# A change to a kernel

A Trainium2 kernel in Tile. Each change is traced through the code before it is run; then its result is given, and at the end why.

## The inputs

From the reference program:

~~~python
D_MODEL = 1024
BATCH = 1
SEQ = 4096
DEPTH = 1
D_G = D_MODEL // 4
N_GROUPS = 5
D_MIX = N_GROUPS * D_G
N_SUB = 4
HEAD_DIM = D_G // N_SUB
CONV_A = 3
CONV_D = 31
CHUNK = 128
POOL_WINDOWS = (2, 4, 8, 16)
MEM_LEN = 256
LN_EPS = 1e-5
DEEPNORM_ALPHA = (2.0 * DEPTH) ** 0.25
DEEPNORM_BETA = (8.0 * DEPTH) ** -0.25
SPLIT_SIZES = (D_G, D_G, D_G, D_G, D_G, D_G, D_G, D_G, D_G, D_MIX)
D_IN = sum(SPLIT_SIZES)
SPLIT_OFFSETS = tuple(int(o) for o in np.cumsum(SPLIT_SIZES)[:-1])
kernel_name = "hybrid_parallel_conv_sgu_pool_conformer_memxattn"
_drawn_inputs = setup_inputs
def setup_inputs(seed: int = 0) -> dict:
    key = jax.random.key(seed)
    ks = jax.random.split(key, 20)
    L = DEPTH
    def nrm(k, shape, scale):
        return jax.random.normal(k, shape, jnp.float32) * scale
    return {
        "x": nrm(ks[0], (BATCH, SEQ, D_MODEL), 1.0),
        "mem": nrm(ks[1], (BATCH, MEM_LEN, D_MODEL), 1.0),
        "w_in": nrm(ks[2], (L, D_MODEL, D_IN), D_MODEL ** -0.5),
        "conv_a_w": nrm(ks[3], (L, CONV_A, D_G), CONV_A ** -0.5),
        "sg_ln_g": 1.0 + nrm(ks[4], (L, D_G), 0.05),
        "sg_ln_b": nrm(ks[5], (L, D_G), 0.05),
        "sg_w": nrm(ks[6], (L, N_SUB, CHUNK, CHUNK), CHUNK ** -0.5),
        "sg_b": 1.0 + nrm(ks[7], (L, N_SUB, CHUNK), 0.1),
        "pool_w": nrm(ks[8], (L, N_SUB, HEAD_DIM, HEAD_DIM), HEAD_DIM ** -0.5),
        "pool_scale": 1.0 + nrm(ks[9], (L, D_G), 0.1),
        "cc_dw_w": nrm(ks[10], (L, CONV_D, D_G), CONV_D ** -0.5),
        "cc_dw_b": nrm(ks[11], (L, D_G), 0.02),
        "cc_ln_g": 1.0 + nrm(ks[12], (L, D_G), 0.05),
        "cc_ln_b": nrm(ks[13], (L, D_G), 0.05),
        "cc_pw_w": nrm(ks[14], (L, D_G, D_G), D_G ** -0.5),
        "w_kv": nrm(ks[15], (L, D_MODEL, 2 * D_G), D_MODEL ** -0.5),
        "w_out": nrm(ks[16], (L, D_MIX, D_MODEL), D_MIX ** -0.5 * DEEPNORM_BETA),
        "ln_g": 1.0 + nrm(ks[17], (L, D_MODEL), 0.05),
        "ln_b": nrm(ks[18], (L, D_MODEL), 0.05),
    }
def setup_inputs(seed=0):
    import zlib
    import numpy as np
    out = dict(_drawn_inputs(seed))
    spreads = {}
    factors = {'mem': 4.291,
     'sg_ln_g': 51.263,
     'sg_ln_b': 44.727,
     'sg_b': 33.235,
     'pool_scale': 22.829,
     'cc_dw_b': 8.0,
     'cc_ln_g': 33.556,
     'cc_ln_b': 30.047,
     'w_kv': 4.183}
    for name, (base, spread) in spreads.items():
        noise = np.random.default_rng([zlib.crc32(name.encode()), seed]).standard_normal(out[name].shape)
        drawn = base * np.exp(spread * noise) if base else spread * noise
        out[name] = __import__('jax').numpy.asarray(drawn.astype(out[name].dtype))
    for name, factor in factors.items():
        out[name] = (out[name] * factor).astype(out[name].dtype)
    return out
~~~

## The kernel

This version passes the check below.

~~~python
import math
from contextlib import ExitStack
import numpy as np
import concourse.bass as bass
import concourse.tile as tile
from concourse import mybir
from concourse.masks import make_identity
from concourse._compat import with_exitstack
F32 = mybir.dt.float32
F32R = mybir.dt.float32r
I32 = mybir.dt.int32
AF = mybir.ActivationFunctionType
ALU = mybir.AluOpType
AX = mybir.AxisListType
P = 128
SEQ = 4096
DM = 1024
NK = DM // P
T = 512
NB = SEQ // T
NC4 = T // P
DG = 256
DMIX = 1280
NKO = DMIX // P
EPS = 1e-5
ALPHA = 2.0 ** 0.25
TAPS = 31
HALO = 30
CH = 16
GC0 = math.sqrt(2.0 / math.pi)
GC1 = 0.044715
M_XA, M_BA, M_CA, M_U, M_V, M_XC, M_DA, M_DG, M_Q = (0, 2, 4, 6, 8, 10, 12, 14, 16)
M_GA, M_GB, M_GC, M_GD, M_GE = (18, 20, 22, 24, 26)
@with_exitstack
def trunk(ctx, tc, a, out):
    nc = tc.nc
    cp = ctx.enter_context(tc.tile_pool(name="cp", bufs=1))
    wp = ctx.enter_context(tc.tile_pool(name="wp", bufs=20))
    xp = ctx.enter_context(tc.tile_pool(name="xp", bufs=11))
    rp = ctx.enter_context(tc.tile_pool(name="rp", bufs=3))
    tp = ctx.enter_context(tc.tile_pool(name="tp", bufs=4))
    sp = ctx.enter_context(tc.tile_pool(name="sp", bufs=4))
    pm = ctx.enter_context(tc.tile_pool(name="pm", bufs=4, space=bass.MemoryType.PSUM))
    pa = ctx.enter_context(tc.tile_pool(name="pa", bufs=4, space=bass.MemoryType.PSUM))
    dp = ctx.enter_context(tc.tile_pool(name="dp", bufs=1, space=bass.MemoryType.DRAM))
    uid = [0]
    def nm(s):
        uid[0] += 1
        return f"{s}_{uid[0]}"
    SLOTS = {"din": 4, "acc": 3, "ln": 4, "gd": 4, "th": 2, "c": 6, "k": 7, "q": 2}
    def tt(tag):
        n = T + 32 if tag in ("din", "c") else T
        return tp.tile([P, n], F32, tag=tag, name=nm(tag), bufs=SLOTS[tag])
    def const(shape, src=None, dt=F32):
        t = cp.tile(shape, dt, name=nm("c"), tag=nm("ct"))
        if src is not None:
            nc.sync.dma_start(out=t, in_=src)
        return t
    def bank(pool, tag):
        return pool.tile([P, T], F32, tag=tag, name=nm(tag))
    def split(src, pool, tag):
        shape = list(src.shape)
        hi = pool.tile(shape, F32R, tag=tag, name=nm("hi"))
        lo = pool.tile(shape, F32R, tag=tag, name=nm("lo"))
        split_to(hi, lo, src)
        return hi, lo
    def split_to(hi, lo, src):
        nc.scalar.copy(out=hi, in_=src)
        nc.vector.tensor_tensor(out=lo, in0=src, in1=hi.bitcast(F32), op=ALU.subtract)
    def rstd_of(dst, var, n, eps):
        x = sp.tile([P, n], F32, tag="nx", name=nm("nx"))
        nc.vector.tensor_scalar(out=x, in0=var, scalar1=float(eps), scalar2=None, op0=ALU.add)
        y = sp.tile([P, n], F32, tag="ny", name=nm("ny"))
        nc.vector.tensor_scalar(out=y.bitcast(I32), in0=x.bitcast(I32), scalar1=-0.5, scalar2=float(0x5F3759DF),
                                op0=ALU.mult, op1=ALU.add)
        for it in range(3):
            s = sp.tile([P, n], F32, tag="na", name=nm("na"))
            nc.vector.tensor_tensor(out=s, in0=y, in1=y, op=ALU.mult)
            b = sp.tile([P, n], F32, tag="nb", name=nm("nb"))
            nc.vector.scalar_tensor_tensor(out=b, in0=s, scalar=-0.5, in1=x, op0=ALU.mult, op1=ALU.mult)
            z = dst if it == 2 else sp.tile([P, n], F32, tag="ny", name=nm("ny"))
            nc.vector.scalar_tensor_tensor(out=z, in0=b, scalar=1.5, in1=y, op0=ALU.add, op1=ALU.mult)
            y = z
    def load_w(m):
        raw = rp.tile([P, NK, P], F32, tag="raw", name=nm("wraw"))
        nc.sync.dma_start(out=raw, in_=a["w_in"][m])
        return split(raw, wp, "w")
    def load_x(b):
        his, los = [], []
        for k in range(0, NK, 2):
            raw = rp.tile([P, 2, T], F32, tag="raw", name=nm("xraw"))
            nc.sync.dma_start(out=raw, in_=a["xT"][:, k:k + 2, b * T:(b + 1) * T])
            hi, lo = split(raw, xp, "x")
            his += [hi[:, 0], hi[:, 1]]
            los += [lo[:, 0], lo[:, 1]]
        return his, los
    def inproj(w, x):
        whi, wlo = w
        xhi, xlo = x
        ps = bank(pm, "mm")
        for k in range(NK):
            nc.tensor.matmul(out=ps, lhsT=whi[:, k], rhs=xlo[k], start=(k == 0), stop=False)
            nc.tensor.matmul(out=ps, lhsT=wlo[:, k], rhs=xhi[k], start=False, stop=False)
            nc.tensor.matmul(out=ps, lhsT=whi[:, k], rhs=xhi[k], start=False, stop=(k == NK - 1))
        return ps
    h = [dp.tile([NKO, P, T], F32, tag=f"h{b}", name=f"h{b}") for b in range(NB)]
    ident = const([P, P])
    make_identity(nc, ident)
    def load_first():
        raw = rp.tile([P, NK, P], F32, tag="raw", name=nm("wraw"))
        w = [wp.tile([P, NK, P], F32R, tag="w", name=nm("w")) for _ in range(2)]
        his, los = [], []
        def half(k4):
            sl = slice(k4, k4 + 4)
            nc.sync.dma_start(out=raw[:, sl], in_=a["w_in"][M_DG, :, sl])
            split_to(w[0][:, sl], w[1][:, sl], raw[:, sl])
        half(0)
        for k in range(NK):
            if k == 4:
                half(4)
            if k % 2 == 0:
                hi, lo = (xp.tile([P, 2, T], F32R, tag="x", name=nm("x")) for _ in range(2))
            xr = tt("k" if k < 6 else "q")
            nc.sync.dma_start(out=xr, in_=a["xT"][:, k, :T])
            his.append(hi[:, k % 2])
            los.append(lo[:, k % 2])
            split_to(his[k], los[k], xr)
        return tuple(w), (his, los)
    PH_DA = [M_DG, M_DA, M_DG + 1, M_DA + 1, M_GD, M_GD + 1, M_XA, M_CA, M_BA, M_GA]
    PH_EB = [M_Q, M_V, M_V + 1, M_Q + 1, M_GE, M_U, M_GE + 1, M_U + 1, M_GB, M_GB + 1]
    PH_AC = [M_XA + 1, M_CA + 1, M_BA + 1, M_GA + 1, M_GC, M_GC + 1]
    def start(phase, first=None):
        w0, x = first or (load_w(phase[0]), load_x(0))
        w = {phase[0]: w0}
        for m in phase[1:]:
            w[m] = load_w(m)
        return w, x
    at_start = start(PH_DA, load_first())
    dww = const([P, 2, TAPS], a["dw_w"])
    caw = const([P, 2, 3], a["conv_a"])
    dwb1 = const([P, 2], a["dw_b"])
    dwb = const([P, 2])
    nc.vector.tensor_scalar(out=dwb, in0=dwb1, scalar1=2.0, scalar2=None, op0=ALU.mult)
    dlg = const([P, 2], a["cc_g"])
    dlb = const([P, 2], a["cc_b"])
    wpw = tt("k")[:, :2 * DG].rearrange("p (k n) -> p k n", k=2)
    nc.sync.dma_start(out=wpw, in_=a["pw"])
    cmask = const([P, 2], a["pool_mask"])
    cinv = const([P, 2], a["pool_inv"])
    ccnt = const([P, 2, CH], a["pool_cnt"])
    def pool_weights():
        bd = tt("c")[:, :2 * P].rearrange("p (i c) -> p i c", i=2)
        nc.vector.memset(bd, 0.0)
        for g in range(4):
            i, j = divmod(g, 2)
            nc.sync.dma_start(out=bd[64 * j:64 * j + 64, i, 64 * j:64 * j + 64], in_=a["pool_w"][g])
        sc = tt("c")[:, :DG]
        nc.sync.dma_start(out=sc, in_=a["pool_scale"])
        res = []
        for i in range(2):
            wt = rp.tile([P, NK, P], F32, tag="raw", name=nm("wct"))
            nc.sync.dma_start(out=wt, in_=a["w_cT"][i])
            wf = rp.tile([P, NK, P], F32, tag="raw", name=nm("wcf"))
            for k4 in range(0, NK, 4):
                ps = bank(pa, "ax").rearrange("p (k c) -> p k c", k=4)
                for k in range(4):
                    nc.tensor.matmul(out=ps[:, k], lhsT=wt[:, k4 + k], rhs=bd[:, i], start=True, stop=True)
                nc.vector.tensor_tensor(
                    out=wf[:, k4:k4 + 4], in0=ps,
                    in1=sc[:, None, P * i:P * i + P].broadcast_to([P, 4, P]), op=ALU.mult)
            res.append(split(wf, wp, "w"))
        return res
    halo = {}
    def keep(key, src):
        t = sp.tile([P, src.shape[1]], F32, tag=f"h{key[0]}", name=nm("hl"))
        nc.gpsimd.tensor_copy(out=t, in_=src)
        halo[key] = t
    def begin(b, key, dst):
        if b == 0:
            nc.gpsimd.memset(dst, 0.0)
        else:
            nc.gpsimd.tensor_copy(out=dst, in_=halo[key])
    def d_in(b, i, w, x):
        pg = inproj(w[M_DG + i], x)
        th = tt("th")
        nc.scalar.activation(out=th[:, :T], in_=pg, func=AF.Tanh, scale=0.5)
        pd = inproj(w[M_DA + i], x)
        din = tt("din")
        begin(b, ("d", i), din[:, :HALO])
        nc.vector.scalar_tensor_tensor(out=din[:, HALO:HALO + T], in0=th[:, :T], scalar=1.0, in1=pd,
                                       op0=ALU.add, op1=ALU.mult)
        keep(("d", i), din[:, T:T + HALO])
        return din
    def d_conv(din, i):
        acc = tt("acc")[:, :T]
        nc.scalar.activation(out=acc, in_=din[:, 0:T], func=AF.Identity, bias=dwb[:, i:i + 1],
                             scale=dww[:, i, 0:1])
        for k in range(1, TAPS):
            nc.vector.scalar_tensor_tensor(out=acc, in0=din[:, k:k + T], scalar=dww[:, i, k:k + 1],
                                           in1=acc, op0=ALU.mult, op1=ALU.add)
        return acc
    def gate(ps, tag):
        g = tt(tag)[:, :T]
        nc.scalar.activation(out=g, in_=ps, func=AF.Silu)
        return g
    def pooling(b, i, w, x):
        px = inproj(w[M_XC + i], x)
        xw = tt("c")
        begin(b, ("c", i), xw[:, :CH])
        nc.scalar.copy(out=xw[:, CH:CH + T], in_=px)
        keep(("c", i), xw[:, T:T + CH])
        s = xw
        shifts = (1, 2) if i == 0 else (1, 2, 4, 8)
        need = sum(shifts)
        end = CH + T
        for n, d in enumerate(shifts):
            need -= d
            st = CH - need
            r = tt("c")
            if n == len(shifts) - 1:
                nc.vector.scalar_tensor_tensor(out=r[:, st:end], in0=s[:, st - d:end - d],
                                               scalar=cmask[:, i:i + 1], in1=s[:, st:end],
                                               op0=ALU.mult, op1=ALU.add)
            else:
                nc.vector.tensor_tensor(out=r[:, st:end], in0=s[:, st:end], in1=s[:, st - d:end - d],
                                        op=ALU.add)
            s = r
        y = tt("c")[:, :T]
        nc.vector.scalar_tensor_tensor(out=y, in0=s[:, CH:end], scalar=cinv[:, i:i + 1],
                                       in1=xw[:, CH:end], op0=ALU.mult, op1=ALU.subtract)
        if b == 0:
            q = tt("c")
            nc.vector.tensor_tensor(out=q[:, :CH], in0=s[:, CH:2 * CH], in1=ccnt[:, i], op=ALU.mult)
            nc.vector.tensor_tensor(out=y[:, :CH], in0=q[:, :CH], in1=xw[:, CH:2 * CH], op=ALU.subtract)
        g = gate(inproj(w[M_GC + i], x), "c")
        nc.vector.tensor_tensor(out=y, in0=y, in1=g, op=ALU.mult)
        nc.sync.dma_start(out=h[b][4 + i], in_=y)
    def stats(toks):
        mv = sp.tile([P, NC4, 2], F32, tag="mv", name=nm("mv"))
        for c in range(NC4):
            st = sp.tile([P, 6], F32, tag="st", name=nm("st"))
            nc.vector.bn_stats(out=st, in_=toks[c])
            nc.vector.bn_aggr(out=mv[:, c], in_=st)
        rs = sp.tile([P, NC4], F32, tag="rs", name=nm("rs"))
        rstd_of(rs, mv[:, :, 1], NC4, 4.0 * EPS)
        return mv, rs
    def token_norm(srcs):
        toks = []
        for c2 in range(2):
            ps = bank(pa, "ax").rearrange("p (c n) -> p c n", c=2)
            for c in range(2):
                for i in range(2):
                    nc.tensor.transpose(out=ps[:, c, P * i:P * i + P],
                                        in_=srcs[i][:, (2 * c2 + c) * P:(2 * c2 + c + 1) * P], identity=ident)
                toks.append(ps[:, c])
        mv, rs = stats(toks)
        nb = sp.tile([P, NC4], F32, tag="nmr", name=nm("nmr"))
        nc.vector.scalar_tensor_tensor(out=nb, in0=mv[:, :, 0], scalar=-1.0, in1=rs, op0=ALU.mult, op1=ALU.mult)
        norms = []
        for c in range(NC4):
            if c % 2 == 0:
                n = tt("ln")[:, :T].rearrange("p (c n) -> p c n", c=2)
            nc.scalar.activation(out=n[:, c % 2], in_=toks[c], func=AF.Identity, bias=nb[:, c:c + 1],
                                 scale=rs[:, c:c + 1])
            norms.append(n[:, c % 2])
        return norms
    def d_out(b, norms, gd):
        zs = []
        for i in range(2):
            ps = bank(pa, "ax")
            for c in range(NC4):
                nc.tensor.transpose(out=ps[:, P * c:P * c + P], in_=norms[c][:, P * i:P * i + P],
                                    identity=ident)
            z = tt("ln")[:, :T]
            nc.scalar.activation(out=z, in_=ps, func=AF.Silu, bias=dlb[:, i:i + 1], scale=dlg[:, i:i + 1])
            zs.append(z)
        for i in range(2):
            ps = bank(pa, "ax")
            for k in range(2):
                nc.tensor.matmul(out=ps, lhsT=wpw[:, k, P * i:P * i + P], rhs=zs[k], start=(k == 0), stop=(k == 1))
            y = tt("ln")[:, :T]
            nc.vector.tensor_tensor(out=y, in0=ps, in1=gd[i], op=ALU.mult)
            nc.sync.dma_start(out=h[b][6 + i], in_=y)
    sgg = const([P, 2])
    def setup_eb():
        k1, k2 = ([tt("k").rearrange("p (j m) -> p j m", j=2).bitcast(F32R) for _ in range(2)] for _ in range(2))
        vm = tt("k")[:, :T].rearrange("p (i m) -> p i m", i=2)
        wT = tt("k")[:, :T].rearrange("p (h t) -> p h t", h=4)
        sgc = tt("k")[:, :DG].rearrange("p (i t) -> p i t", i=2)
        pk = [bank(pa, "ax") for _ in range(2)]
        pv = [bank(pa, "ax") for _ in range(2)]
        for k in range(NK):
            wk = tt("c")[:, :T]
            nc.sync.dma_start(out=wk, in_=a["w_kv"][k])
            mt = tt("c")[:, :256]
            nc.sync.dma_start(out=mt, in_=a["memT"][k])
            for i in range(2):
                nc.tensor.matmul(out=pk[i][:, :256], lhsT=wk[:, P * i:P * i + P], rhs=mt,
                                 start=(k == 0), stop=(k == NK - 1))
                nc.tensor.matmul(out=pv[i][:, :256], lhsT=mt[:, P * i:P * i + P], rhs=wk[:, 256:512],
                                 start=(k == 0), stop=(k == NK - 1))
        for i in range(2):
            nc.vector.memset(k2[i][64:].bitcast(F32), 0.0)
            for j in range(2):
                src = pk[i][64 * j:64 * j + 64, :256]
                for d in (0, 64):
                    nc.scalar.mul(out=k1[i][d:d + 64, j], in_=src, mul=0.125)
                nc.vector.scalar_tensor_tensor(out=k2[i][:64, j], in0=src, scalar=0.125,
                                               in1=k1[i][:64, j].bitcast(F32), op0=ALU.mult, op1=ALU.subtract)
            nc.scalar.mul(out=vm[:, i], in_=pv[i][:, :256], mul=0.5)
        raw = tt("c")[:, :T].rearrange("p (h t) -> p h t", h=4)
        nc.sync.dma_start(out=raw, in_=a["sg_wT"])
        nc.gpsimd.affine_select(out=wT, in_=raw, pattern=[[0, 4], [1, P]], compare_op=ALU.is_ge, fill=0.0,
                                base=0, channel_multiplier=-1)
        g0 = sp.tile([P, 2], F32, tag="g0", name="g0")
        nc.sync.dma_start(out=g0, in_=a["sg_g"])
        nc.vector.tensor_scalar(out=sgg, in0=g0, scalar1=0.25, scalar2=None, op0=ALU.mult)
        bb = tt("c")[:, :DG]
        nc.sync.dma_start(out=bb, in_=a["sg_b_bc"])
        bs = tt("c")[:, :DG].rearrange("p (i t) -> p i t", i=2)
        nc.sync.dma_start(out=bs, in_=a["sg_bs"])
        ps = bank(pa, "ax")
        for i in range(2):
            for j in range(2):
                g = 2 * i + j
                nc.tensor.matmul(out=ps[64 * j:64 * j + 64, P * i:P * i + P], lhsT=bb[:, 64 * g:64 * g + 64],
                                 rhs=wT[:, g], start=True, stop=True)
        s = tt("c")[:, :DG].rearrange("p (i t) -> p i t", i=2)
        nc.vector.tensor_tensor(out=s, in0=ps[:, :DG].rearrange("p (i t) -> p i t", i=2), in1=bs, op=ALU.add)
        nc.vector.tensor_scalar(out=sgc, in0=s, scalar1=0.25, scalar2=None, op0=ALU.mult)
        return (k1, k2), vm, wT, sgc
    def gelu2(ps):
        sq = tt("th")[:, :T]
        nc.scalar.activation(out=sq, in_=ps, func=AF.Square)
        z = tt("th")[:, :T]
        nc.vector.scalar_tensor_tensor(out=z, in0=sq, scalar=1.0 / GC1, in1=ps, op0=ALU.add, op1=ALU.mult)
        t = tt("th")[:, :T]
        nc.scalar.activation(out=t, in_=z, func=AF.Tanh, scale=GC0 * GC1)
        r = tt("din")[:, :T]
        nc.vector.scalar_tensor_tensor(out=r, in0=t, scalar=1.0, in1=ps, op0=ALU.add, op1=ALU.mult)
        return r
    def silu2(ps):
        t = tt("th")[:, :T]
        nc.scalar.activation(out=t, in_=ps, func=AF.Tanh, scale=0.5)
        r = tt("gd")[:, :T]
        nc.vector.scalar_tensor_tensor(out=r, in0=t, scalar=1.0, in1=ps, op0=ALU.add, op1=ALU.mult)
        return r
    def queries(i, w, x):
        pq = inproj(w[M_Q + i], x)
        qs = []
        for j in range(2):
            q = tt("q").bitcast(F32R)
            src = pq[64 * j:64 * j + 64]
            nc.scalar.copy(out=q[:64], in_=src)
            nc.vector.tensor_tensor(out=q[64:], in0=src, in1=q[:64].bitcast(F32), op=ALU.subtract)
            qs.append(q)
        return qs
    def softmax(i, qs, kk):
        pn = [[None] * NC4 for _ in range(2)]
        for c2 in range(2):
            sc = [bank(pa, "ax").rearrange("p (c m) -> p c m", c=2) for _ in range(2)]
            for c in range(2):
                t0 = (2 * c2 + c) * P
                for j in range(2):
                    for r, k in enumerate(kk):
                        nc.tensor.matmul(out=sc[j][:, c], lhsT=qs[j][:, t0:t0 + P], rhs=k[i][:, j],
                                         start=(r == 0), stop=(r == 1))
            for j in range(2):
                mx = sp.tile([P, 2], F32, tag="mx", name=nm("mx"))
                nc.vector.tensor_reduce(out=mx, in_=sc[j], axis=AX.X, op=ALU.max, negate=True)
                e = tt("c")[:, :T].rearrange("p (c m) -> p c m", c=2)
                su = sp.tile([P, 2], F32, tag="su", name=nm("su"))
                for c in range(2):
                    nc.scalar.activation(out=e[:, c], in_=sc[j][:, c], func=AF.Exp, bias=mx[:, c:c + 1],
                                         accum_out=su[:, c:c + 1])
                ri = sp.tile([P, 2], F32, tag="ri", name=nm("ri"))
                nc.vector.reciprocal(out=ri, in_=su)
                for c in range(2):
                    nc.vector.tensor_scalar(out=e[:, c], in0=e[:, c], scalar1=ri[:, c:c + 1], scalar2=None,
                                            op0=ALU.mult)
                    pn[j][2 * c2 + c] = e[:, c]
        return pn
    def values(b, i, pn, vm, w, x):
        po = bank(pa, "ax")
        for j in range(2):
            for mc in range(2):
                pt = bank(pa, "ax")
                for c in range(NC4):
                    nc.tensor.transpose(out=pt[:, P * c:P * c + P], in_=pn[j][c][:, P * mc:P * mc + P],
                                        identity=ident)
                pT = tt("acc")[:, :T]
                nc.scalar.copy(out=pT, in_=pt)
                g = 2 * i + j
                nc.tensor.matmul(out=po[64 * j:64 * j + 64], lhsT=vm[:, mc, 64 * g:64 * g + 64], rhs=pT,
                                 start=(mc == 0), stop=(mc == 1))
        g = silu2(inproj(w[M_GE + i], x))
        y = tt("ln")[:, :T]
        nc.vector.tensor_tensor(out=y, in0=po, in1=g, op=ALU.mult)
        nc.sync.dma_start(out=h[b][8 + i], in_=y)
    def inproj_tok(w, x, c2):
        xhi, xlo = x
        ps = bank(pm, "mm")
        for c in range(2):
            t0 = (2 * c2 + c) * P
            for k in range(NK):
                whi, wlo = w[M_V + k // 4]
                whi, wlo = (v.rearrange("p (k n) m -> p k (n m)", n=2)[:, k % 4] for v in (whi, wlo))
                for l, r in ((xlo, whi), (xhi, wlo), (xhi, whi)):
                    nc.tensor.matmul(out=ps[:, DG * c:DG * c + DG], lhsT=l[k][:, t0:t0 + P], rhs=r,
                                     start=(k == 0 and l is xlo), stop=(k == NK - 1 and l is xhi and r is whi))
        return ps
    def normed(vs):
        mv, rs = stats(vs)
        for c in range(NC4):
            nc.vector.tensor_scalar(out=vs[c], in0=vs[c], scalar1=mv[:, c, 0:1], scalar2=rs[:, c:c + 1],
                                    op0=ALU.subtract, op1=ALU.mult)
        return vs
    def mixing(b, vn, ug, wT, sgc):
        for i in range(2):
            ps = bank(pa, "ax")
            for c in range(NC4):
                for j in range(2):
                    g = 2 * i + j
                    nc.tensor.matmul(out=ps[64 * j:64 * j + 64, P * c:P * c + P],
                                     lhsT=vn[c][:, 64 * g:64 * g + 64], rhs=wT[:, g], start=True, stop=True)
            y = tt("ln")[:, :T]
            nc.vector.scalar_tensor_tensor(
                out=y.rearrange("p (c t) -> p c t", c=NC4), in0=ps.rearrange("p (c t) -> p c t", c=NC4),
                scalar=sgg[:, i:i + 1], in1=sgc[:, i:i + 1].broadcast_to([P, NC4, P]), op0=ALU.mult, op1=ALU.add)
            nc.vector.tensor_tensor(out=y, in0=y, in1=ug[i], op=ALU.mult)
            nc.sync.dma_start(out=h[b][2 + i], in_=y)
    def phase_eb(w, x, consts, ahead):
        kk, vm, wT, sgc = consts
        for b in range(NB):
            vs, us = [], []
            def v_of(c2):
                v = gelu2(inproj_tok(w, x, c2))
                vs.extend([v[:, :DG], v[:, DG:]])
            q0 = queries(0, w, x)
            v_of(0)
            p0 = softmax(0, q0, kk)
            v_of(1)
            vn = normed(vs)
            q1 = queries(1, w, x)
            values(b, 0, p0, vm, w, x)
            p1 = softmax(1, q1, kk)
            us = [gelu2(inproj(w[M_U], x))]
            values(b, 1, p1, vm, w, x)
            us.append(gelu2(inproj(w[M_U + 1], x)))
            ug = []
            for i in range(2):
                g = silu2(inproj(w[M_GB + i], x))
                nc.gpsimd.tensor_tensor(out=g, in0=g, in1=us[i], op=ALU.mult)
                ug.append(g)
            if b < NB - 1:
                x = load_x(b + 1)
            else:
                got = ahead()
            mixing(b, vn, ug, wT, sgc)
        return got
    def short_conv(b, i, w, x):
        xs = tt("c")[:, :T]
        nc.scalar.copy(out=xs, in_=inproj(w[M_XA + i], x))
        pca = inproj(w[M_CA + i], x)
        pr = tt("c")
        begin(b, ("a", i), pr[:, :2])
        nc.vector.tensor_tensor(out=pr[:, 2:2 + T], in0=pca, in1=xs, op=ALU.mult)
        keep(("a", i), pr[:, T:T + 2])
        acc = tt("c")[:, :T]
        nc.scalar.activation(out=acc, in_=pr[:, 0:T], func=AF.Copy, scale=caw[:, i, 0:1])
        for k in (1, 2):
            nc.vector.scalar_tensor_tensor(out=acc, in0=pr[:, k:k + T], scalar=caw[:, i, k:k + 1],
                                           in1=acc, op0=ALU.mult, op1=ALU.add)
        pba = inproj(w[M_BA + i], x)
        y = tt("c")[:, :T]
        nc.vector.tensor_tensor(out=y, in0=pba, in1=acc, op=ALU.mult)
        g = gate(inproj(w[M_GA + i], x), "c")
        nc.vector.tensor_tensor(out=y, in0=y, in1=g, op=ALU.mult)
        nc.sync.dma_start(out=h[b][i], in_=y)
    def phase_da(w, x, ahead):
        tail = None
        for b in range(NB):
            dins = [d_in(b, i, w, x) for i in range(2)]
            if tail is not None:
                norms = token_norm(tail[0])
            gd = [gate(inproj(w[M_GD + i], x), "gd") for i in range(2)]
            short_conv(b, 0, w, x)
            if tail is not None:
                d_out(b - 1, norms, tail[1])
            if b < NB - 1:
                x = load_x(b + 1)
            else:
                got = ahead()
            tail = ([d_conv(dins[i], i) for i in range(2)], gd)
        d_out(NB - 1, token_norm(tail[0]), tail[1])
        return got
    def phase_ac(w, x, ahead):
        for b in range(NB):
            short_conv(b, 1, w, x)
            for i in range(2):
                pooling(b, i, w, x)
            if b < NB - 1:
                x = load_x(b + 1)
            else:
                got = ahead()
        return got
    def load_out():
        wo = []
        for k in range(NKO):
            raw = rp.tile([P, DM], F32, tag="raw", name=nm("woraw"))
            nc.sync.dma_start(out=raw, in_=a["w_out"][k])
            wo.append(split(raw, wp, "w"))
        return wo
    def load_h(b):
        hh = []
        for k in range(0, NKO, 2):
            raw = rp.tile([P, 2, T], F32, tag="raw", name=nm("hraw"))
            nc.sync.dma_start(out=raw, in_=h[b][k:k + 2].rearrange("k p t -> p k t"))
            if k < 4:
                hi, lo = split(raw, xp, "x")
                hh += [(hi[:, 0], lo[:, 0]), (hi[:, 1], lo[:, 1])]
            else:
                for j in range(2):
                    hi, lo = (tt(("din", "ln", "gd")[k // 2 - 2])[:, :T].bitcast(F32R) for _ in range(2))
                    split_to(hi, lo, raw[:, j])
                    hh.append((hi, lo))
        return hh
    def to_eb():
        return *start(PH_EB), setup_eb()
    def to_ac():
        w, x = start(PH_AC)
        w[M_XC], w[M_XC + 1] = pool_weights()
        return w, x
    w, x, consts = phase_da(*at_start, to_eb)
    w, x = phase_eb(w, x, consts, to_ac)
    wo = phase_ac(w, x, load_out)
    lng, lnb = ([tt("k")[:, :T] for _ in range(2)] for _ in range(2))
    for n in range(2):
        nc.sync.dma_start(out=lng[n], in_=a["ln_g"][:, T * n:T * n + T])
        nc.sync.dma_start(out=lnb[n], in_=a["ln_b"][:, T * n:T * n + T])
    hn = load_h(0)
    for b in range(NB):
        hh = hn
        for c in range(NC4):
            r0 = b * T + c * P
            if c == 2 and b < NB - 1:
                hn = load_h(b + 1)
            r = [tt("c")[:, :T] for _ in range(2)]
            for n in range(2):
                nc.sync.dma_start(out=r[n], in_=a["x"][r0:r0 + P, T * n:T * n + T])
            st = sp.tile([P, 2, 6], F32, tag="st2", name=nm("st2"))
            ps = [bank(pm, "mm") for _ in range(2)]
            steps = [(n, k) for k in range(NKO) for n in range(2)]
            if r0 == SEQ - P:
                steps.sort()
            for n, k in steps:
                hi, lo = hh[k]
                whi, wlo = wo[k]
                for l, ww in ((lo, whi), (hi, wlo), (hi, whi)):
                    nc.tensor.matmul(out=ps[n], lhsT=l[:, P * c:P * c + P], rhs=ww[:, T * n:T * n + T],
                                     start=(k == 0 and l is lo), stop=(k == NKO - 1 and ww is whi and l is hi))
            for n in range(2):
                nc.vector.scalar_tensor_tensor(out=r[n], in0=r[n], scalar=ALPHA, in1=ps[n],
                                               op0=ALU.mult, op1=ALU.add)
                nc.vector.bn_stats(out=st[:, n], in_=r[n])
            mv = sp.tile([P, 2], F32, tag="mv2", name=nm("mv2"))
            nc.vector.bn_aggr(out=mv, in_=st)
            rs = sp.tile([P, 1], F32, tag="rs2", name=nm("rs2"))
            rstd_of(rs, mv[:, 1:2], 1, EPS)
            for n in range(2):
                nc.vector.scalar_tensor_tensor(out=r[n], in0=r[n], scalar=mv[:, 0:1], in1=lng[n],
                                               op0=ALU.subtract, op1=ALU.mult)
                nc.vector.scalar_tensor_tensor(out=r[n], in0=r[n], scalar=rs, in1=lnb[n],
                                               op0=ALU.mult, op1=ALU.add)
                nc.sync.dma_start(out=out[r0:r0 + P, T * n:T * n + T], in_=r[n])
def _layout(i):
    c = np.ascontiguousarray
    f = {k: np.asarray(v) for k, v in i.items()}
    def ch(v, n=2):
        return c(v.reshape(n, P).T)
    w_in = f["w_in"][0]
    wt = c(w_in.reshape(NK, P, 28, P).transpose(2, 1, 0, 3))
    wt[M_V:M_V + 2] = w_in[:, M_V * P:M_V * P + DG].reshape(2, 4, P, 2, P).transpose(0, 2, 1, 3, 4).reshape(2, P, NK, P)
    cols = np.arange(P)
    win = np.zeros((2, P), np.int64)
    win[0] = np.where(cols < 64, 2, 4)
    win[1] = np.where(cols < 64, 8, 16)
    t1 = np.arange(1, CH + 1)
    arrays = {
        "x": c(f["x"][0]),
        "xT": c(f["x"][0].T.reshape(NK, P, SEQ).transpose(1, 0, 2)),
        "w_in": wt,
        "w_cT": c(w_in[:, M_XC * P:M_XC * P + DG].T.reshape(2, P, NK, P)),
        "w_out": c(f["w_out"][0].reshape(NKO, P, DM)),
        "w_kv": c(f["w_kv"][0].reshape(NK, P, 512)),
        "memT": c(f["mem"][0].T.reshape(NK, P, 256)),
        "dw_w": c(f["cc_dw_w"][0].T.reshape(2, P, TAPS).transpose(1, 0, 2)),
        "dw_b": ch(f["cc_dw_b"][0]),
        "cc_g": ch(f["cc_ln_g"][0]),
        "cc_b": ch(f["cc_ln_b"][0]),
        "pw": c(f["cc_pw_w"][0].reshape(2, P, DG).transpose(1, 0, 2)),
        "pool_w": c(f["pool_w"][0]),
        "pool_scale": c(np.broadcast_to(f["pool_scale"][0], (P, DG))),
        "pool_mask": c((win > 2 * (1 + 3 * np.arange(2))[:, None]).astype(np.float32).T),
        "pool_inv": c((1.0 / win).astype(np.float32).T),
        "pool_cnt": c((1.0 / np.minimum(t1[None, None, :], win[:, :, None])).astype(np.float32).transpose(1, 0, 2)),
        "sg_wT": c(f["sg_w"][0].transpose(2, 0, 1)),
        "sg_g": ch(f["sg_ln_g"][0]),
        "sg_b_bc": c(np.broadcast_to(f["sg_ln_b"][0], (P, DG))),
        "sg_bs": c(np.repeat(f["sg_b"][0].reshape(2, 2, P).transpose(1, 0, 2), 64, axis=0)),
        "conv_a": c(f["conv_a_w"][0].T.reshape(2, P, 3).transpose(1, 0, 2)),
        "ln_g": c(np.broadcast_to(f["ln_g"][0], (P, DM))),
        "ln_b": c(np.broadcast_to(f["ln_b"][0], (P, DM))),
    }
    return arrays
def kernel(**inputs):
    import concourse.bacc as _bacc
    from concourse.bass_utils import run_bass_kernel_spmd as _run
    nc = _bacc.Bacc("TRN2", target_bir_lowering=False, num_devices=1)
    arrays = {f"in_{k}": v for k, v in _layout(inputs).items()}
    aps = {k[3:]: nc.dram_tensor(k, v.shape, mybir.dt.from_np(v.dtype), kind="ExternalInput").ap()
           for k, v in arrays.items()}
    out = nc.dram_tensor("out", (SEQ, DM), F32, kind="ExternalOutput").ap()
    with tile.TileContext(nc) as tc:
        trunk(tc, aps, out)
    r = _run(nc, [arrays], core_ids=[0])
    return r.results[0]["out"].reshape(1, SEQ, DM)
~~~

## The check

Each version is built for the chip and then run in the instruction-level simulator with its race detector on. The run must end, and the outputs must be finite and agree with the reference within bounds. A version can fail by a data race, a semaphore race, a deadlock, NaN or inf, wrong values, a read of memory that it has not written, or a refusal by the build. The simulator fills memory that was never written with NaN and refuses most reads of bytes that still belong to an earlier tile. Tile gives a tile its slot at its first write; tiles of one tag take their slots in the order in which the code first writes them, while other ready work may be reordered; a deadlock over slots is found when the kernel is built. The race detector takes semaphore waits and drains, with what follows from them, as order. Queue order serves between TensorE's matmuls and transposes, except in the row-tile case below; on another engine it does not order a compute instruction's write after an earlier compute instruction's read, whatever the distance. It also counts as data races, when nothing orders them, two engines on one PSUM bank and 32-partition quadrant, reads included; two matmuls from different row tiles of one tiling mode into one bank and quadrant; and two Pool instructions in which different Q7 cores both read or both write the same 16 partitions, the cores being counted from each operand's start partition. A wait on an engine's compute instruction covers its earlier compute instructions. Most reads of SBUF or PSUM bytes last written under another tensor's name are refused, padding included.

## Change 1, to the kernel above

~~~diff
--- before.py
+++ after.py
@@ -47,7 +47,7 @@
     def nm(s):
         uid[0] += 1
         return f"{s}_{uid[0]}"
-    SLOTS = {"din": 4, "acc": 3, "ln": 4, "gd": 4, "th": 2, "c": 6, "k": 7, "q": 2}
+    SLOTS = {"din": 4, "acc": 3, "ln": 4, "gd": 4, "th": 2, "c": 6, "k": 8, "q": 2}
     def tt(tag):
         n = T + 32 if tag in ("din", "c") else T
         return tp.tile([P, n], F32, tag=tag, name=nm(tag), bufs=SLOTS[tag])
@@ -143,8 +143,10 @@
     nc.vector.tensor_scalar(out=dwb, in0=dwb1, scalar1=2.0, scalar2=None, op0=ALU.mult)
     dlg = const([P, 2], a["cc_g"])
     dlb = const([P, 2], a["cc_b"])
-    wpw = tt("k")[:, :2 * DG].rearrange("p (k n) -> p k n", k=2)
-    nc.sync.dma_start(out=wpw, in_=a["pw"])
+    wpw0, wpw1, wpw2 = (tt("k").rearrange("p (k n) -> p k n", k=2) for _ in range(3))
+    nc.sync.dma_start(out=wpw0, in_=a["pw"])
+    wpw = wpw1.bitcast(F32R), wpw2.bitcast(F32R)
+    split_to(*wpw, wpw0)
     cmask = const([P, 2], a["pool_mask"])
     cinv = const([P, 2], a["pool_inv"])
     ccnt = const([P, 2, CH], a["pool_cnt"])
@@ -273,11 +275,19 @@
                                     identity=ident)
             z = tt("ln")[:, :T]
             nc.scalar.activation(out=z, in_=ps, func=AF.Silu, bias=dlb[:, i:i + 1], scale=dlg[:, i:i + 1])
-            zs.append(z)
+            zhi, zlo = (tt("c")[:, :T].bitcast(F32R) for _ in range(2))
+            nc.scalar.copy(out=zhi, in_=z)
+            nc.gpsimd.tensor_tensor(out=zlo, in0=z, in1=zhi.bitcast(F32), op=ALU.subtract)
+            zs.append((zhi, zlo))
+        whi, wlo = wpw
         for i in range(2):
             ps = bank(pa, "ax")
+            sl = slice(P * i, P * i + P)
             for k in range(2):
-                nc.tensor.matmul(out=ps, lhsT=wpw[:, k, P * i:P * i + P], rhs=zs[k], start=(k == 0), stop=(k == 1))
+                zhi, zlo = zs[k]
+                nc.tensor.matmul(out=ps, lhsT=wlo[:, k, sl], rhs=zhi, start=(k == 0), stop=False)
+                nc.tensor.matmul(out=ps, lhsT=whi[:, k, sl], rhs=zhi, start=False, stop=False)
+                nc.tensor.matmul(out=ps, lhsT=whi[:, k, sl], rhs=zlo, start=False, stop=(k == 1))
             y = tt("ln")[:, :T]
             nc.vector.tensor_tensor(out=y, in0=ps, in1=gd[i], op=ALU.mult)
             nc.sync.dma_start(out=h[b][6 + i], in_=y)
@@ -440,9 +450,9 @@
             v_of(0)
             p0 = softmax(0, q0, kk)
             v_of(1)
-            vn = normed(vs)
             q1 = queries(1, w, x)
             values(b, 0, p0, vm, w, x)
+            vn = normed(vs)
             p1 = softmax(1, q1, kk)
             us = [gelu2(inproj(w[M_U], x))]
             values(b, 1, p1, vm, w, x)
~~~

### Trace

1. The diff, hunk by hunk.
- `SLOTS["k"]` goes from 7 to 8 in pool `tp`, one more 2048-byte slot.
- `wpw` becomes three `k` tiles: `wpw0` (DMA target, F32), and `wpw1`, `wpw2` viewed as F32R and filled by `split_to`.
- `d_out` adds four tiles of tag `c` per call (`zhi`, `zlo` for i = 0, 1), a ScalarE copy and a Pool subtract for each i, and three F32R matmuls per k in place of one F32 matmul, into the same `pa` bank.
- `phase_eb` moves `vn = normed(vs)` to after `queries(1)` and `values(b, 0)`; this touches `din` and small `sp` tiles.

2. Space. Free room is small, so bytes per partition are added, with 32-byte padding.
- `cp`: 512 + 256 (`dww`, 248) + 128 (`ccnt`) + 8 × 32 (`caw`, `dwb1`, `dwb`, `dlg`, `dlb`, `cmask`, `cinv`, `sgg`) = 1152.
- `wp`: 20 × 4096 = 81920. `xp`: 11 × 4096 = 45056. `rp`: 3 × 4096 = 12288.
- `tp`: din 8704, acc 6144, ln 8192, gd 8192, th 4096, c 13056, k 16384, q 4096, total 68864.
- `sp`, four buffers each: `nx`, `ny`, `na`, `nb` 512; the three halo tags (128 + 64 + 32) × 4 = 896; `mv`, `st`, `rs`, `nmr`, `g0`, `mx`, `su`, `ri`, `mv2`, `rs2` 1280; `st2` 256; total 2944.
- The sum is 212224. The Trainium skill's SBUF page gives 224 KiB active less 16 KiB of descriptor scratch, about 212,800 bytes. About 600 bytes remain, so the printed tiles fit, narrowly. Small constants of the builder are not printed.

3. Shapes and dtypes of the weight split. `tt("k")` is [128, 512]; `"p (k n) -> p k n", k=2` gives [128, 2, 256], which matches `a["pw"]`. `split_to(*wpw, wpw0)` writes `hi` by `nc.scalar.copy` and `lo` by a VectorE subtract reading `hi.bitcast(F32)`. All 512 columns of both are written before `d_out` reads `wlo[:, k, sl]` with `sl` 0:128 or 128:256. Nothing unwritten is read.

4. Slots of `k` at the start. `load_first` first-writes six `k` tiles (k < 6). `wpw0` is the seventh and `wpw1` the eighth. `wpw2` is the ninth: does it wait on something that needs it? It needs one `xr` released, and an `xr` is read only by its own `split_to`. That completes without `wpw2`. `wpw0` is released after the split.

5. Slots of `k` in `setup_eb`, called at b = 7 before `d_out(7)`. `wpw1` and `wpw2` are live until `d_out(7)`, leaving 8 − 2 = 6. The first writes go k2/k1 for i = 0 and `vm`, then k2/k1 for i = 1 (five tiles), then `wT` sixth, then `sgc` seventh. `sgc` must therefore wait for the matmuls of `d_out(7)`. The earlier count was 7 − 1 = 6 free, with the same wait, but `d_out` then used no `c` tiles. The new coupling needs its own test.

6. Can `d_out(7)` be starved of `c` slots by the blocked `sgc`? The write `nc.vector.tensor_scalar(out=sgc, in0=s, ...)` keeps `s`, a `c` tile, alive. The other `c` tiles of `setup_eb`:
- The `wk` and `mt` pairs are released by the K-loop matmuls.
- `raw` is released by `affine_select` into `wT`, which has the sixth `k` slot.
- `bb` is released by the four matmuls into `ps`.
- `bs` is released by the add that writes `s`.

So one of six `c` slots is held, and five are free for `zhi0, zlo0, zhi1, zlo1`. The matmuls then run, `wpw1` and `wpw2` are released, and `sgc` follows. The `pa` bank of `ps` is released when `s` is written, so it does not block `token_norm(7)`. The cycle does not form.

7. A middle trip, b = 3. `short_conv(3, 0)` first-writes `xs, pr, acc, y, g` in `c`, and none of its readers depends on `d_out(2)`. `d_out(2)` then takes four slots as those are released. All four stay live until the second k of the second i, and four of six fit. At b = 0 `d_out` is not called. On the last trip `phase_eb` first-writes its `e` tiles after the `z` tiles, so they cannot get ahead of them.

8. The `ln` tag in `d_out`: two `norms` tiles and two `z` tiles fill four slots. The `y` tiles wait for releases. `norms` tiles go free after the transposes, and each `z` after its copy and Pool subtract. No `z` waits on a `y` of the same `d_out`.

9. Is the Pool operation legal? `nc.gpsimd.tensor_tensor(out=zlo, in0=z, in1=zhi.bitcast(F32), ...)` has all operands in SBUF; `z` is the ScalarE result in `ln`, not the bank `ps`. The PSUM page's rule that Pool cannot touch PSUM is kept. Every operand starts at partition 0 with 128 partitions, so each Q7 core stays on its own 16. `zhi` comes from ScalarE and `zlo` goes to TensorE; both are tile dependencies that Tile guards by semaphores. The output type is F32R, which is written rather than relabelled F32 data, so the matmul operand is rounded like the others.

10. Matmul group. For each i, the first matmul has `start=(k == 0)`, five follow with start False, and the last has `stop=(k == 1)`. The bank holds one group of 512 columns, and no other start falls inside it. The sum is wlo·zhi + whi·zhi + whi·zlo over both k. The missing wlo·zlo term is second order, as in `inproj`. With the factors of `cc_ln_g` and `cc_ln_b` near 30, relative error is unchanged by scale. `z` is scaled nowhere else, and `gd[i]` still multiplies once.

11. The moved `normed`. `vs` is complete after `v_of(1)`, with four views in two `din` tiles. Between the old and new place, `queries` and `values` read `q`, `pn`, `vm` and PSUM, never `vs`. `vn` is next read by `mixing`, later. `din` live tiles are two `v`, then two `us`: four slots. Does any tile taken by `values(0)` wait on `normed`? `acc`, `ln`, `gd`, `th` and `pa` do not. In `normed`, each overwrite of `vs[c]` needs `rs`, computed from all the `bn_stats` reads through waited dependencies, so the write after read is ordered.

12. `softmax(1)` needs `c` slots beyond the four of `p0`. Two are free, and `values(b, 0, p0)` still precedes it in code and frees the rest.

13. Weighing. No step gave a certain failure. The riskiest new access is the `c` allocation in `d_out(7)` while `s` is held by the waiting `sgc`; five free slots against four needed closes it. The second risk is the about 600 bytes left in SBUF. The forecast is that the build completes and values agree.

Verdict before the run: it passes the check (chance of passing: 86 in 100).

### Result

The version passed the check.

## Why change 1 passed

A near version deadlocked:

~~~text
DeadlockException: Deadlock detected!
Tile k_640_3872 (needed by I-3960, InstTensorScalarAffineSelect from kernel.py::323) is waiting for a slot of tag 'k' of pool 'tp' (bufs=7); all of that tag's slots are held by k_62_210, k_635_3867, k_636_3868, k_637_3869, k_638_3870, k_639_3871, k_63_211.
Tile q_736_4365 (needed by I-4366, InstTensorCopy from kernel.py::364) is waiting for a slot of tag 'q' of pool 'tp' (bufs=2); all of that tag's slots are held by q_703_4160, q_704_4163.
[cut]
~~~

From that version to this one:

~~~diff
--- before.py
+++ after.py
@@ -48,5 +48,5 @@
         uid[0] += 1
         return f"{s}_{uid[0]}"
-    SLOTS = {"din": 4, "acc": 3, "ln": 4, "gd": 4, "th": 2, "c": 6, "k": 7, "q": 2}
+    SLOTS = {"din": 4, "acc": 3, "ln": 4, "gd": 4, "th": 2, "c": 6, "k": 8, "q": 2}
     def tt(tag):
         n = T + 32 if tag in ("din", "c") else T
@@ -276,5 +276,5 @@
             z = tt("ln")[:, :T]
             nc.scalar.activation(out=z, in_=ps, func=AF.Silu, bias=dlb[:, i:i + 1], scale=dlg[:, i:i + 1])
-            zhi, zlo = (tt("k").bitcast(F32R) for _ in range(2))
+            zhi, zlo = (tt("c")[:, :T].bitcast(F32R) for _ in range(2))
             nc.scalar.copy(out=zhi, in_=z)
             nc.gpsimd.tensor_tensor(out=zlo, in0=z, in1=zhi.bitcast(F32), op=ALU.subtract)
~~~

The tightest place is the last trip of `phase_da`. `to_eb` runs `setup_eb()` before `d_out(NB - 1, ...)`, while `wpw1` and `wpw2` still hold two `k` slots. With `"k": 8`, six are left: four for `k1`/`k2`, one for `vm`, one for `wT`. Only `sgc`, the seventh, waits. `zhi` and `zlo` now come from `tt("c")`, so `d_out` runs and frees the weight halves, and `sgc` follows.

The near version had seven slots. Its message lists k_62_210 and k_63_211, likely the weight halves, and k_635_3867 to k_639_3871, likely `k1`, `k2` and `vm`. The `affine_select` into `wT` (k_640_3872) waits. The halves wait for the last `d_out`, whose `tt("k")` tiles are first written after `wT`, which closes the cycle.

The count of 8 matters beside the tag (not run separately). With seven slots `wT` would still wait, so `s` could not be written. The `zhi` tiles follow `s` in tag `c`, and the cycle would remain. The deciding rule, first writes of one tag in code order, comes from the stated check. The held slots come from the message.

On a chip. No chip run of this version is shown, and a pass in the simulator leaves that open.

The trace in hindsight. The forecast was right. Steps 5 and 6 decided it: 8 − 2 = 6 slots reach `wT`, only `sgc` waits, and the four split tiles find five free `c` slots beside `s`. Recounted, step 2's 212224 bytes and about 600 left hold, as do six matmuls per bank in step 10 and two free `c` slots in step 12. The pass settles the doubts over SBUF space, the `c` slots and the moved `normed` for the simulator. Step 2 left the builder's own small constants uncounted, since they are not printed. Step 6 counts `c` slots but leaves unsaid that `s` must be first written before `zhi`; `wT` having a slot satisfies this.

To carry over. When a change makes a long-lived weight into several tiles of a shared tag, count that tag's slots at the phase handover. Check that the last reader of those tiles needs no tile queued, in first-write order, behind one that waits for them.
